# A change to a kernel

A Trainium2 kernel in raw Bass. Each change is traced through the code before it is run; then its result is given, and at the end why.

## The inputs

From the reference program:

~~~python
D_MODEL = 1024
BATCH = 1
SEQ = 256
DEPTH = 4
CTX_LEN = 256
GRID_W = 64
N_MIXERS = 3
EPS = 1e-6
NA_HEADS = 16
NA_HEAD_DIM = D_MODEL // NA_HEADS
NA_KH = 8
NA_KW = 16
NA_SCALE = NA_HEAD_DIM ** -0.5
RET_HEADS = 4
RET_QK_DIM = D_MODEL // RET_HEADS
RET_V_DIM = 2 * D_MODEL // RET_HEADS
RET_CHUNK = 128
ROPE_BASE = 10000.0
CONV_WIDTH = 31
FFN_HIDDEN = 2816
FFN_CONV_WIDTH = 3
N_NA_LAYERS = (DEPTH + 2) // 3
N_RET_LAYERS = (DEPTH + 1) // 3
N_CONV_LAYERS = DEPTH // 3
kernel_name = 'hybrid_na_retnet_conformer_dit'
F32 = jnp.float32
_drawn_inputs = setup_inputs
def setup_inputs(seed: int = 0) -> dict:
    key = jax.random.key(seed)
    ks = iter(jax.random.split(key, 48))
    D = D_MODEL
    def nrm(shape, scale):
        return jax.random.normal(next(ks), shape, F32) * scale
    base_logit = jnp.log(jnp.power(2.0, 5.0 + jnp.arange(RET_HEADS, dtype=F32)) - 1.0)
    return {
        'x': nrm((BATCH, SEQ, D), 1.0),
        'c': nrm((BATCH, D), 1.0),
        'ctx': nrm((BATCH, CTX_LEN, D), 1.0),
        'c_ctx': nrm((D,), 1.0),
        'ada_w': nrm((DEPTH, D, 6 * D), D ** -0.5),
        'ada_b': nrm((DEPTH, 6 * D), 0.02),
        'norm_mix': 1.0 + nrm((DEPTH, D), 0.1),
        'norm_ffn': 1.0 + nrm((DEPTH, D), 0.1),
        'na_w_qkv': nrm((N_NA_LAYERS, D, 3 * D), D ** -0.5),
        'na_w_o': nrm((N_NA_LAYERS, D, D), D ** -0.5),
        'na_q_gain': 1.0 + nrm((N_NA_LAYERS, NA_HEAD_DIM), 0.1),
        'na_k_gain': 1.0 + nrm((N_NA_LAYERS, NA_HEAD_DIM), 0.1),
        'na_rpb': nrm((N_NA_LAYERS, NA_HEADS, 2 * NA_KH - 1, 2 * NA_KW - 1), 0.1),
        'ret_w_q': nrm((N_RET_LAYERS, D, RET_HEADS * RET_QK_DIM), D ** -0.5),
        'ret_w_k': nrm((N_RET_LAYERS, D, RET_HEADS * RET_QK_DIM), D ** -0.5),
        'ret_w_v': nrm((N_RET_LAYERS, D, RET_HEADS * RET_V_DIM), D ** -0.5),
        'ret_w_g': nrm((N_RET_LAYERS, D, RET_HEADS * RET_V_DIM), D ** -0.5),
        'ret_w_o': nrm((N_RET_LAYERS, RET_HEADS * RET_V_DIM, D), (RET_HEADS * RET_V_DIM) ** -0.5),
        'ret_gn_gain': 1.0 + nrm((N_RET_LAYERS, RET_HEADS * RET_V_DIM), 0.1),
        'ret_decay_logit': base_logit + nrm((N_RET_LAYERS, 2, RET_HEADS), 0.1),
        'cv_w_pw1': nrm((N_CONV_LAYERS, D, 2 * D), D ** -0.5),
        'cv_b_pw1': nrm((N_CONV_LAYERS, 2 * D), 0.02),
        'cv_w_dw': nrm((N_CONV_LAYERS, CONV_WIDTH, D), CONV_WIDTH ** -0.5),
        'cv_b_dw': nrm((N_CONV_LAYERS, D), 0.02),
        'cv_ln_g': 1.0 + nrm((N_CONV_LAYERS, D), 0.1),
        'cv_ln_b': nrm((N_CONV_LAYERS, D), 0.02),
        'cv_w_pw2': nrm((N_CONV_LAYERS, D, D), D ** -0.5),
        'cv_b_pw2': nrm((N_CONV_LAYERS, D), 0.02),
        'ffn_w_up': nrm((DEPTH, D, 2 * FFN_HIDDEN), D ** -0.5),
        'ffn_w_dw': nrm((DEPTH, FFN_CONV_WIDTH, FFN_HIDDEN), FFN_CONV_WIDTH ** -0.5),
        'ffn_b_dw': nrm((DEPTH, FFN_HIDDEN), 0.02),
        'ffn_w_down': nrm((DEPTH, FFN_HIDDEN, D), FFN_HIDDEN ** -0.5),
    }
def setup_inputs(seed=0):
    import zlib
    import numpy as np
    out = dict(_drawn_inputs(seed))
    spreads = {}
    factors = {'na_q_gain': 4.091,
     'na_k_gain': 4.361,
     'na_rpb': 8.0,
     'cv_b_pw1': 8.0,
     'cv_b_dw': 8.0,
     'cv_ln_b': 8.0,
     'cv_b_pw2': 6.909,
     'ffn_b_dw': 3.375}
    for name, (base, spread) in spreads.items():
        noise = np.random.default_rng([zlib.crc32(name.encode()), seed]).standard_normal(out[name].shape)
        drawn = base * np.exp(spread * noise) if base else spread * noise
        out[name] = __import__('jax').numpy.asarray(drawn.astype(out[name].dtype))
    for name, factor in factors.items():
        out[name] = (out[name] * factor).astype(out[name].dtype)
    return out
~~~

## The kernel

This version passes the check below. Parts that the changes do not touch are left out, as marked.

~~~python
from contextlib import ExitStack
import numpy as np
import concourse.bass as bass
from concourse import mybir
F32 = mybir.dt.float32
F32R = mybir.dt.float32r
ALU = mybir.AluOpType
ACT = mybir.ActivationFunctionType
AX = mybir.AxisListType.X
P = 128
D = 1024
C = D // P
CTX = 256
SEQ = 256
T = CTX + SEQ
# ... lines 16 to 25 left out
NA_KW = 16
# ... lines 27 to 30 left out
RET_QK = D // RET_HEADS
RET_V = 2 * D // RET_HEADS
# ... lines 33 to 40 stand in the diff
FFN_H = 2816
FC = FFN_H // P
DOWN = (8, 8, 6)
SLOTS = 4
LEAD = 3
GROUP = 8 * P
# ... lines 47 to 50 left out
ADA_QK = 4
ADA_FIRST = ADA_START + ADA_QK
QUAD = P // 4
COND_SLOTS = 3
# ... lines 55 to 64 left out
class Step:
    def __init__(self, first, per=0, i=0):
        self.first, self.per, self.i = first, per, i
        self.slot = first % SLOTS
        self.n = first + per * i
        self.lap = first // SLOTS + (per // SLOTS) * i
    def ahead(self, k):
        return Step(self.first + k, self.per, self.i)
# ... lines 73 to 75 left out
    for layer in range(DEPTH):
        p = {"mix": group, "mix_tile": tile, "mix_ready": ready}
# ... lines 78 to 112 left out
        self.last = layer == DEPTH - 1
# ... lines 114 to 136 left out
def peeled(engine, count):
    yield 0, True
    if count > 1:
# ... lines 140 to 146 stand in the diff
        def sb(name, shape, dt=F32):
            return ctx.enter_context(nc.sbuf_tensor(name, shape, dt))
        def sem(name):
            return ctx.enter_context(nc.semaphore(name))
        X = sb("X", [P, C, T])
        Hhi = sb("Hhi", [P, C, T], F32R)
        Hlo = sb("Hlo", [P, C, T], F32R)
        Whi = sb("Whi", [P, SLOTS, GROUP], F32R)
        with nc.sbuf_tensor("raw", [P, SLOTS, GROUP], F32) as raw:
            pass
        Wlo = sb("Wlo", [P, SLOTS, GROUP], F32R)
        with nc.sbuf_tensor("scores_lo", [P, 6, T], F32R) as scores_lo:
# ... lines 159 to 167 left out
        scale = sb("scale", [P, 2, C, 2])
# ... lines 169 to 178 left out
        cvf = csilu[:, :, :].rearrange("p c r -> p (c r)")[:, 0:C * CONV_W].rearrange("p (c w) -> p c w", w=CONV_W)
        fff = sb("fff", [P, DEPTH, FC, 4])
        one = sb("one", [P, P])
        one_head = sb("one_head", [P, P])
        ident = sb("ident", [P, P])
# ... lines 184 to 192 left out
        def region(*tensors):
            with ExitStack() as stack:
                return [stack.enter_context(nc.sbuf_tensor(n, s, dt)) for n, s, dt in tensors]
# ... lines 196 to 220 left out
        Ahi_all, Vhi, Vlo = region(("Ahi", [P, 2 * C, T], F32R), ("Vhi", [P, TB, 2 * D], F32R),
                                   ("Vlo", [P, TB, 2 * D], F32R))
        OT, = region(("OT", [P, RET_VC, T], F32))
        Yhi, Ylo = region(("Yhi", [P, RET_VC, T], F32R), ("Ylo", [P, RET_VC, T], F32R))
        _, rope_t = region(("ret_skip", [P, 2 * C * T + 2 * TB * 2 * D], F32), ("rope_t", [P, 4, SEQ], F32))
        A = [[hb[:, 0, :], square[:, 0, :], square[:, 1, :]], [hb[:, 1, :], root[:, :], total[:, :]]]
        Ahi = [[Ahi_all[:, j, :] for j in (2 * h, 2 * h + 1, C + 2 * h)] for h in range(RET_HEADS)]
# ... lines 228 to 239 stand in the diff
        ada_used = sem("ada_used")
        v_made = sem("v_made")
# ... lines 242 to 248 left out
        raw_loaded = [sem(f"raw_loaded{s}") for s in range(SLOTS)]
# ... lines 250 to 254 left out
        weights_used = sem("weights_used")
        tile_free = sem("tile_free")
# ... lines 257 to 314 left out
        gate_silu = sem("gate_silu")
        y_made = sem("y_made")
# ... lines 317 to 326 stand in the diff
        pool_begun = sem("pool_begun")
        product_made = sem("product_made")
        pool_added = sem("pool_added")
        conv_done = sem("conv_done")
# ... lines 331 to 348 left out
        LN_SQUARES = [total[:, :], square[:, 0, :], square[:, 1, :], hb[:, 0, :],
                      root[:, :], hb[:, 1, :], square[:, 0, :], square[:, 1, :]]
# ... lines 351 to 358 stand in the diff
            return 1 + 2 * (C - 1) + 2 * (HALVED[r] == 2) if r else 0
        def sum_first(r):
# ... lines 361 to 396 left out
        def _(sp):
            for src, dst in FIRST_CONSTS:
                full = dst[tuple(slice(None) for _ in dst.shape)]
                sp.dma_start(full, src).then_inc(first_loaded, 16)
            for nth, piece in enumerate(FIRST_SLICES):
                if nth == 2:
                    for s in range(SLOTS):
                        sp.dma_start(raw[:, s, :], weights[s, :, :]).then_inc(raw_loaded[s], 16)
                for q in range(4 * piece, 4 * piece + 4):
                    sp.dma_start(ada_raw[:, q, :], ada[q, :, :]).then_inc(first_ada[q], 16)
            def load_ada(n):
                if n:
                    sp.wait_ge(ada_used, n)
                for q in range(4):
                    sp.dma_start(ada_ring[:, q, :], ada[4 * (ADA_START + n) + q, :, :]).then_inc(ada_loaded[q], 16)
            def refill(first, laps):
                with sp.Fori(0, laps) as i:
                    for s in range(SLOTS):
# ... lines 415 to 427 stand in the diff
            last = layers[-1]
            sp.wait_ge(tile_free, FREE0 + last["down_tile"] + C)
            sp.dma_start(out, X[:, :, XT]).then_inc(out_stored, 16)
            sp.wait_ge(out_stored, 16)
        @block.gpsimd
        def _(pool):
# ... lines 434 to 437 left out
            def add_square(r, nth, c, tok):
                g.tensor_tensor(square[:, c % 2, tok], X[:, c, tok], X[:, c, tok], ALU.mult).then_inc(sum_step, 1)
                pool.wait_ge(sum_step, sum_first(r) + 2 + 2 * nth)
                g.tensor_tensor(total[:, tok], total[:, tok], square[:, c % 2, tok], ALU.add).then_inc(sum_step, 1)
            def scale_weights(n, per=0, i=0):
                pool.wait_ge(cond_weighed, weighed(n) + per * i)
                w = cond_w[:, n % COND_SLOTS, :]
                g.tensor_tensor(w, w, cond[:, 0, :], ALU.mult).then_inc(cond_scaled, 1)
            def after_residual(r, tile0, tok):
                clear_total(r, tok)
                whole = C - 1 - (HALVED[r] == 2)
                for c in range(whole):
                    pool.wait_ge(tile_free, FREE0 + tile0 + 1 + c)
                    add_square(r, c, c, tok)
                if whole == C - 2:
                    pool.wait_ge(ctx_added, ctx_first(r) + 1)
                    add_square(r, whole, whole, CT)
                    pool.wait_ge(tile_free, FREE0 + tile0 + 1 + whole)
                    add_square(r, whole + 1, whole, XT)
            def pairs_staged(layer):
# ... lines 458 to 462 left out
                for half in range(2):
                    if half:
                        pool.wait_ge(rel_ready, 2 * j + 1)
                    for par in range(2):
                        for a in range(6):
                            at = (j * NA_HEADS + some * half) * RPB_H * RPB_W + (a + 5 - par) * RPB_W - 48
                            src = bass.AP(rpb.tensor, at, [[1, GRID_W], [RPB_H * RPB_W, some], [1, GRID_W]])
                            dst = rel_in[:, :, :].rearrange("p (h a) k -> p h a k", a=6)
                            g.dma_start(dst[64 * par:64 * par + 64, :, a, :], src).then_inc(rel_loaded, 16)
# ... lines 472 to 484 left out
                for n, (i, par, b) in enumerate(h.units):
                    if b < 2:
                        pool.wait_ge(inverted, h.u0 // 2 + n // 2 + 1)
                        g.tensor_scalar(prob[n % 6][:, CT], prob[n % 6][:, CT], rinv[:, n // 2 % 4, par:par + 1], None,
                                        ALU.mult).then_inc(narrow_scaled, 1)
# ... lines 490 to 498 left out
            for layer, p in enumerate(layers):
# ... lines 500 to 502 left out
                    out_tile = p["mix_tile"] + 24
                elif layer % 3 == 1:
                    def add(dst, a0, b0):
                        return g.tensor_tensor(dst, decay_t[:, 0, a0:a0 + CTX], decay_t[:, 1, b0:b0 + CTX], ALU.add)
                    for h in range(RET_HEADS):
# ... lines 508 to 513 left out
                        for b, (left, right) in enumerate((((P, 3 * P), (3 * P, P)), ((0, 2 * P), (2 * P, 0)),
# ... lines 515 to 517 left out
                            add(A[h % 2][b][:, CT], *left).then_inc(mask_made, 1)
                            add(A[h % 2][b][:, XT], *right).then_inc(mask_made, 1)
                    pool.wait_ge(ret_out, 3 * RET_HEADS)
# ... lines 521 to 529 stand in the diff
                            pool.wait_ge(product_made, i + 1)
                            if n == 0:
                                pool.wait_ge(pool_begun, c + 1)
                            else:
                                pool.wait_ge(pool_added, i)
                            g.tensor_tensor(pooled[:, c % 2, :], pooled[:, c % 2, :], products[:, i % PRODUCTS, :],
# ... lines 536 to 542 left out
                    out_tile = p["mix_tile"] + 16
# ... lines 544 to 551 left out
        def _(pe):
# ... lines 553 to 564 left out
            def tile(index, static, groups, hi, lo, tok, ready=None):
                pe.wait_ge(tile_free, index + 1)
                dst, k, count = bank[static % 4], 0, sum(n for _, n in groups)
                for st, n in groups:
                    pe.wait_ge(lo_split, st.n + 1)
                    for q in range(n):
                        if ready:
                            pe.wait_ge(ready[0], ready[1] + k + 1)
                        last = three(dst[:, tok], st, slice(P * q, P * q + P), hi[:, k, tok], lo[:, k, tok],
                                     k == 0, k == count - 1)
                        k += 1
                    last.then_inc(weights_used, 1)
            def two_tiles(index, steps, tok, ready):
                pe.wait_ge(tile_free, index + 2)
                pe.wait_ge(lo_split, steps[1].n + 1)
                for k in range(C):
                    pe.wait_ge(h_ready, ready + k + 1)
                    for m in range(2):
                        last = three(bank[m][:, tok], steps[m], slice(P * k, P * k + P), Hhi[:, k, tok],
                                     Hlo[:, k, tok], k == 0, k == C - 1)
                        if k == C - 1:
                            last.then_inc(weights_used, 1)
            def three_tiles(index, steps, ready, r):
# ... lines 588 to 592 left out
                pe.wait_ge(tile_free, index + 2)
                pe.wait_ge(lo_split, steps[1].n + 1)
# ... lines 595 to 614 left out
            def last_halves(index, tiles, groups, hi, lo, r):
# ... lines 616 to 625 left out
                done = 0
                for m in tiles:
                    k = 0
                    for st, n in groups[m]:
                        for q in range(n):
# ... lines 631 to 636 left out
                            k, done = k + 1, done + 1
# ... lines 638 to 689 left out
                pe.wait_ge(tile_free, p["mix_tile"] + 4)
# ... lines 691 to 727 left out
            def na(layer, p):
# ... lines 729 to 735 left out
                for nth, tok in ((0, ALL), (1, XT if last_layer else ALL)):
                    for i, first in ((0, True), (1, False)) if layer == 0 else peeled(pe, 2):
                        steps = [Step(p["mix"] + 8 * nth + m, 4, i) for m in range(4)]
# ... lines 739 to 749 left out
                            three_tiles(p["mix_tile"], steps[:3], p["mix_ready"], 2 * layer)
# ... lines 751 to 753 left out
                                tile(p["mix_tile"] + k, m, [(steps[m], C)], Hhi, Hlo, tok)
# ... lines 755 to 806 left out
                        pe.wait_ge(tile_free, FREE0 + p["mix_tile"] + 2 * C + TB)
                    if s == 1:
                        pe.wait_ge(tile_free, FREE0 + p["mix_tile"] + 2 * C + 2 * TB)
# ... lines 810 to 823 left out
                    tile(p["mix_tile"] + 24 + m, m, groups[m], Hhi, Hlo, tok)
                if not last_layer:
                    last_halves(p["mix_tile"] + 28, (2, 3), groups[4:], Hhi, Hlo, 1)
            def retention(p):
                for i, first in peeled(pe, 4):
                    if first:
                        three_tiles(p["mix_tile"], [Step(p["mix"] + m) for m in range(3)], p["mix_ready"], 2)
                    for m in range(3 if first else 0, 4):
                        tile(p["mix_tile"] + m + 4 * i, m, [(Step(p["mix"] + m, 4, i), C)], Hhi, Hlo, ALL)
                tokens_major(p["v"], 4, p["mix_tile"] + 16)
                pe.wait_ge(rope_step, 17)
                def scores(h):
                    for kb in range(TB):
                        if h and kb < 3:
                            pe.wait_ge(weighted, 3 * (h - 1) + kb + 1)
                        elif h == 0 and kb in (0, 2):
                            pe.wait_ge(tile_free, FREE0 + p["mix_tile"] + (28 if kb == 0 else 29))
                        dst = bank[kb][:, :] if kb < 2 else bank[2][:, CTX * (kb - 2):CTX * (kb - 1)]
# ... lines 842 to 846 left out
                def mix_values(h):
                    for kb in range(TB):
                        pe.wait_ge(score_lo, 3 * h + min(kb, 2) + 1)
                        for b in range(0 if kb < 2 else 2, TB):
                            if h and kb == 0:
                                pe.wait_ge(gn_done, TB * (h - 1) + b + 1)
                            if h == 0 and kb == 0 and b == 0:
                                pe.wait_ge(tile_free, FREE0 + p["mix_tile"] + 32)
                            at = P * b if kb < 2 else CTX * (kb - 2) + P * (b - 2)
                            hi, lo = (a[min(kb, 2)][:, at:at + P] for a in (Ahi[h], Alo[h % 2]))
# ... lines 857 to 870 left out
                            tile(p["mix_tile"] + 32 + m, m, [(Step(p["g"] + m), C)], Hhi, Hlo, ALL)
                    mix_values(h)
                tile(p["mix_tile"] + 34, 2, [(Step(p["g"] + 2), C)], Hhi, Hlo, ALL)
# ... lines 874 to 882 left out
                        tile(p["mix_tile"] + 32 + m + 4 * i, m, [(Step(p["g"] + m, 4, i), C)], Hhi, Hlo, ALL)
                groups = [[(Step(p["o"] + 2 * m), 8), (Step(p["o"] + 2 * m + 1), 8)] for m in range(C)]
                for m in range(C - 1):
                    tile(p["mix_tile"] + 48 + m, m, groups[m], Yhi, Ylo, ALL,
                         (tile_free, FREE0 + p["mix_tile"] + 32) if m == 0 else None)
                last_halves(p["mix_tile"] + 52, (3,), groups[4:], Yhi, Ylo, 3)
            def conv(p):
                def gated(c):
                    steps = [Step(p["mix"] + 2 * c + m) for m in range(2)]
                    if c == 0:
                        three_tiles(p["mix_tile"], steps + [steps[1].ahead(1)], p["mix_ready"], 4)
                    else:
                        for m in range(1 if c == 1 else 0, 2):
                            tile(p["mix_tile"] + 2 * c + m, 2 * c + m, [(steps[m], C)], Hhi, Hlo, ALL)
# ... lines 897 to 912 stand in the diff
                        for i in range(n_added * C - PE_ADDS, n_added * C):
                            pe.wait_ge(product_made, i + 1)
                            last = t.matmul(bank[6 + k][:, :], ident[:, :], products[:, i % PRODUCTS, :],
                                            start=False, stop=i == n_added * C - 1)
                    last.then_inc(conv_done, 1)
# ... lines 918 to 923 left out
                for c in range(C):
                    if c + 1 < C:
                        gated(c + 1)
# ... lines 927 to 933 stand in the diff
                        keep_warm(3)
                    mean_of(c)
                keep_warm(26)
                for n, (done, count, part) in enumerate(((ln_added, 3, total), (ln_added_too, 2, root),
                                                         (ln_square, C, LN_SQUARES[C - 1]))):
                    pe.wait_ge(done, count)
                    for b in range(TB):
                        last = t.matmul(bank[5][:, 2 * b:2 * b + 2], part[:, P * b:P * b + P], one[:, 0:2],
                                        start=n == 0 and b == 0, stop=n == 2 and b == TB - 1)
                last.then_inc(ln_used, 1)
                keep_warm(6)
                pe.wait_ge(ln_diagonal, 1)
                t.matmul(bank[4][:, :], one[:, :], diagonal[:, :], start=True, stop=True).then_inc(ln_spread, 1)
                keep_warm(14)
                groups = [[(Step(p["o"] + m), C)] for m in range(C)]
                for i, first in ((0, True), (1, False)):
                    if first:
                        two_tiles(p["mix_tile"] + 16, [Step(p["o"] + m) for m in range(2)], ALL, p["o_ready"])
                    for m in range(2 if first else 0, 4 if first else 2):
                        tile(p["mix_tile"] + 16 + m + 4 * i, m, groups[m if first else 4 + m], Hhi, Hlo, ALL)
                last_halves(p["mix_tile"] + 20, (2, 3), groups[4:], Hhi, Hlo, 5)
            def ffn(layer, p):
# ... lines 956 to 963 left out
                for i, first in peeled(pe, FC // 2):
                    steps = [Step(p["up"] + m, 4, i) for m in range(4)]
# ... lines 966 to 1004 left out
        def _(act):
            a = nc.scalar
            def split_group(st):
                act.wait_ge(raw_loaded[st.slot], 16 * (st.lap + 1))
                a.activation(Whi[:, st.slot, :], raw[:, st.slot, :], ACT.Copy).then_inc(hi_split, 1)
            def split(st):
                st = st.ahead(LEAD)
                if not isinstance(st.n, int) or st.n < n_groups:
                    split_group(st)
# ... lines 1014 to 1065 left out
            def na(layer, p):
# ... lines 1067 to 1122 left out
                def exponentials(n):
# ... lines 1124 to 1128 left out
                    a.activation(prob[n % 6][:, keys], bank[n % 4][:, keys], ACT.Exp, bias=peak[:, n % 4:n % 4 + 1],
                                 scale=1.0 if b < 2 else -1.0, accum_out=psum_p[:, n // 2 % 4, par:par + 1]).then_inc(exped, 1)
# ... lines 1131 to 1154 left out
            def retention(p):
                act.wait_ge(weights_used, p["mix"])
                act.dma_start(cos_sin[:, :, :], rope).then_inc(cos_loaded, 16)
                act.dma_start(cvf, cv_filter).then_inc(cos_loaded, 16)
                act.wait_ge(lg_step, 2)
                a.activation(small[:, 1, :], small[:, 0, :], ACT.Exp, scale=-1.0).then_inc(lg_step, 1)
# ... lines 1161 to 1165 left out
                for i in bodies(act, 2):
                    for y in range(2):
                        for quarter in range(4):
                            split(Step(p["v"] + 4 * y + quarter, 8, i))
                        act.wait_ge(weights_used, Step(p["v"] + 4 * y + 3, 8, i).n + 1)
# ... lines 1171 to 1174 left out
                def decays(h):
                    act.wait_ge(dist_loaded, 16 * (h + 1))
                    for way in range(2):
                        lg = log_gamma[:, RET_HEADS * way + h:RET_HEADS * way + h + 1]
                        a.activation(decay_t[:, way, :], decay_t[:, way, :], ACT.Exp, scale=lg).then_inc(decayed, 1)
                def high_scores(h):
                    act.wait_ge(ret_scored, 3 * h + 3)
                    for b in range(3):
                        act.wait_ge(weighted, 3 * h + b + 1)
                        a.activation(Ahi[h][b], A[h % 2][b], ACT.Copy).then_inc(score_hi, 1)
# ... lines 1185 to 1197 left out
                for c in range(RET_VC):
                    act.wait_ge(gn_turned, c + 1)
                    a.activation(OT[:, c, :], bank[4 + c % 4][:, :], ACT.Copy).then_inc(ot_copied, 1)
                a.preload_act_table(ACT.Silu)
                for i, first in peeled(act, 4):
                    for m in range(4):
                        st = Step(p["g"] + m, 4, i)
                        act.wait_ge(weights_used, st.n + 1)
# ... lines 1206 to 1209 left out
                        a.activation(Yhi[:, m + 4 * i, :], ring[m], ACT.Copy).then_inc(y_hi, 1)
                a.preload_act_table(ACT.Sqrt)
# ... lines 1212 to 1230 stand in the diff
                    act.wait_ge(weights_used, steps[1].n + 1)
                    a.activation(glu_s[:, k, :], bank[2 * k + 1][:, :], ACT.Sigmoid,
                                 bias=cvb[:, 1, c:c + 1]).then_inc(glu_sigmoid, 1)
                    if c == 0:
# ... lines 1235 to 1251 stand in the diff
                        if n == 0:
                            if c >= 2:
                                act.wait_ge(taps_summed, c - 1)
                            a.activation(pooled[:, k, :].rearrange("p (s n) -> p s n", s=2), window, ACT.Copy, scale=w)\
                                .then_inc(pool_begun, 1)
                            continue
                        i = n_added * c + n - 1
                        if i >= PRODUCTS:
# ... lines 1260 to 1267 stand in the diff
                    if c >= 6:
                        act.wait_ge(ln_added, c - 5)
                    a.activation(LN_SQUARES[c], Wc[:, c, :], ACT.Square).then_inc(ln_square, 1)
                act.wait_ge(ln_used, 1)
                a.activation(token_root[:, :], bank[5][:, 0:2 * TB], ACT.Sqrt, bias=eps[:, :], scale=1.0 / D)\
                    .then_inc(ln_root, 1)
                a.preload_act_table(ACT.Silu)
                for c in range(C):
                    act.wait_ge(ln_scaled, c + 1)
                    a.activation(hb[:, c % 2, :], hb[:, c % 2, :], ACT.Silu, bias=cvb[:, 4, c:c + 1],
                                 scale=cvb[:, 3, c:c + 1]).then_inc(ln_silu, 1)
                    act.wait_ge(ln_silu, c + 1)
                    a.activation(Hhi[:, c, :], hb[:, c % 2, :], ACT.Copy).then_inc(h_hi, 1)
# ... lines 1281 to 1283 left out
            def ffn(layer, p):
# ... lines 1285 to 1290 left out
                for i in bodies(act, FC // 2):
                    for m in range(4):
                        split(Step(p["up"] + m, 4, i))
                        k = m // 2
                        act.wait_ge(tile_free, FREE0 + p["up_tile"] + m + 1 + 4 * i)
                        if m % 2 == 0:
                            a.activation(cv[:, k, tok], cv[:, k, tok], ACT.Gelu_apprx_tanh).then_inc(gelu_done, 1)
                        else:
                            a.activation(Ghi[:, k + 2 * i, tok], cv[:, k, tok], ACT.Copy).then_inc(g_hi, 1)
# ... lines 1300 to 1349 left out
        def _(dve):
# ... lines 1351 to 1355 left out
            def split(st):
                st = st.ahead(LEAD)
                if not isinstance(st.n, int) or st.n < n_groups:
                    split_group(st)
            mod_slices = mod[:, :, :, :].rearrange("p l c s -> p (l c) s")
            bias_slices = bias_ada[:, :, :].rearrange("p l c -> p (l c)")
            def weigh(n, scratch, per=0, i=0, follows=True):
                slot = n % COND_SLOTS
# ... lines 1364 to 1375 left out
            def cond_store(n, per=0, i=0):
                slot, k = n % COND_SLOTS, 4 * ADA_FIRST + n
# ... lines 1378 to 1633 left out
            def retention(p):
# ... lines 1635 to 1644 left out
                for i in bodies(dve, 4):
                    for k in range(2):
# ... lines 1647 to 1657 left out
                        v.tensor_copy(QKr[:, j + 1, CT], second[:, CT]).then_inc(tile_free, 1)
                        dve.wait_ge(tile_free, FREE0 + p["mix_tile"] + 2 * k + 2 + 4 * i)
# ... lines 1660 to 1664 left out
                for i in bodies(dve, 2):
                    for y in range(2):
                        for quarter in range(4):
                            split(Step(p["v"] + 4 * y + quarter, 8, i))
                        for b in range(TB):
                            dve.wait_ge(ret_v_hi, TB * y + b + 1 + 2 * TB * i)
                            at = bass.ts(2 * i + y, 512)
                            v.tensor_tensor(Vlo[:, b, at], bank[V_BANKS[y][b]][:, :], Vhi[:, b, at].bitcast(F32),
                                            ALU.subtract).then_inc(tile_free, 1)
                def weighted_scores(h):
                    for b in range(3):
                        dve.wait_ge(ret_scored, 3 * h + b + 1)
                        dve.wait_ge(mask_made, 6 * h + 2 * b + 2)
                        v.scalar_tensor_tensor(A[h % 2][b], bank[b][:, :], RET_QK ** -0.5, A[h % 2][b],
                                               ALU.mult, ALU.mult).then_inc(weighted, 1)
# ... lines 1680 to 1684 left out
                for h in range(RET_HEADS):
# ... lines 1686 to 1698 left out
                    for b in range(TB):
                        v.tensor_scalar(On[:, b, RET_V * h:RET_V * (h + 1)], bank[4 + b][:, :], mv[:, b, 0:1],
                                        sd4[:, b:b + 1], ALU.subtract, ALU.mult).then_inc(gn_done, 1)
                    if h == 2:
                        split(Step(p["g"]))
                for i, first in peeled(dve, 4):
                    for m in range(4):
                        dve.wait_ge(gate_silu, m + 1 + 4 * i)
                        v.scalar_tensor_tensor(ring[m], OT[:, m + 4 * i, :], gn[:, bass.ds(m + 4 * i, 1)],
                                               ring[m], ALU.mult, ALU.mult).then_inc(y_made, 1)
# ... lines 1709 to 1712 left out
                        v.tensor_tensor(Ylo[:, m + 4 * i, :], ring[m], Yhi[:, m + 4 * i, :].bitcast(F32),
                                        ALU.subtract).then_inc(tile_free, 1)
                projected(1, 0, p["o"], 2, ALL, lambda m: ())
            def conv(p):
                sums = [bank[b][:, :].rearrange("p (s n) -> p s n", s=2) for b in (4, 5)]
                z4 = odd[:, :, :].rearrange("p k (s n) -> p k s n", s=2)
                inside = slice(CONV_PAD, CONV_PAD + CTX)
                def add_pe_taps(c):
                    dve.wait_ge(conv_done, c + 1)
                    dve.wait_ge(tap_done, (len(taps) + 1) * (c + 1))
                    v.scalar_tensor_tensor(odd[:, c % 2, :], bank[6 + c % 2][:, :], cvb[:, 2, c:c + 1], odd[:, c % 2, :],
                                           ALU.add, ALU.add).then_inc(pe_taps_in, 1)
                    dve.wait_ge(pe_taps_in, c + 1)
# ... lines 1726 to 1739 stand in the diff
                    if c == 0:
                        split(steps[0])
                    dve.wait_ge(tile_free, FREE0 + p["mix_tile"] + 2 * c + 1)
                    dve.sem_inc(tile_free, 1)
                    done = (len(taps) + 1) * c
                    for n, tap in enumerate(taps):
                        w = cvf[:, c, tap:tap + 1]
                        acc = sums[n % 2]
                        if n < 2:
                            v.tensor_scalar(acc, U[:, k, :, tap:tap + CTX], w, None, ALU.mult).then_inc(tap_done, 1)
                        else:
                            dve.wait_ge(tap_done, done + n - 1)
# ... lines 1752 to 1764 stand in the diff
                add_pe_taps(C - 1)
                dve.wait_ge(ln_stat, 1)
                for c in range(C):
                    v.tensor_tensor(Wc[:, c, :], Wc[:, c, :], bank[0][:, :], ALU.subtract).then_inc(ln_centred, 1)
# ... lines 1769 to 1785 left out
                for c in range(C):
                    if c >= 2:
                        dve.wait_ge(h_ready, p["o_ready"] + c - 1)
                    v.tensor_tensor(hb[:, c % 2, :], Wc[:, c, :], bank[4][:, :], ALU.mult).then_inc(ln_scaled, 1)
# ... lines 1790 to 1792 left out
                def biased_out(c, src, tok):
                    dve.wait_ge(tile_free, FREE0 + p["mix_tile"] + 16 + c - 1)
                    v.tensor_scalar(glu_s[:, c % 2, tok], src[:, tok], cvb[:, 5, c:c + 1], None, ALU.add)\
                        .then_inc(cv_y, 1)
                for c in range(C - 2):
                    st = Step(p["o"] + c)
                    dve.wait_ge(weights_used, st.n + 1)
# ... lines 1800 to 1803 left out
                def add(c, src, half, hs, done):
                    if half == 0:
                        dve.wait_ge(tile_free, FREE0 + p["mix_tile"] + 16 + c - 1)
# ... lines 1807 to 1811 left out
            def ffn(layer, p):
# ... lines 1813 to 1815 left out
                for i, first in peeled(dve, FC // 2):
                    for m in range(4):
                        st = Step(p["up"] + m, 4, i)
                        k, j = m // 2, m // 2 + 2 * i
                        dve.wait_ge(weights_used, st.n + 1)
                        if m % 2 == 0:
# ... lines 1822 to 1825 left out
                            v.tensor_scalar(c3, u3, f[:, 0, 1:2], f[:, 0, 3:4], ALU.mult, ALU.add).then_inc(ffn_tap, 1)
                            dve.wait_ge(ffn_tap, 2 * FC * layer + 2 * k + 1 + 4 * i)
                            v.scalar_tensor_tensor(c3[:, :, 1:], u3[:, :, :-1], f[:, 0, 0:1], c3[:, :, 1:],
                                                   ALU.mult, ALU.add).then_inc(ffn_tap, 1)
                            dve.wait_ge(ffn_tap, 2 * FC * layer + 2 * k + 2 + 4 * i)
                            v.scalar_tensor_tensor(c3[:, :, :-1], u3[:, :, 1:], f[:, 0, 2:3], c3[:, :, :-1],
                                                   ALU.mult, ALU.add).then_inc(tile_free, 1)
# ... lines 1833 to 1846 left out
            dve.sem_inc(tile_free, FREE0)
# ... lines 1848 to 1889 left out
def _stream(a):
    parts = []
    for layer in range(DEPTH):
# ... lines 1893 to 1904 left out
        up = _whole(a["ffn_w_up"][layer]).reshape(2, FC, P, GROUP).transpose(1, 0, 2, 3)
        parts.append(up.reshape(-1, P, GROUP))
        down = _tile_groups(a["ffn_w_down"][layer])
        down = np.pad(down, ((0, 0), (0, 0), (0, 24 - FC), (0, 0)))
        parts.append(down.reshape(C, P, 3, GROUP).transpose(0, 2, 1, 3).reshape(-1, P, GROUP))
    return np.concatenate(parts)
# ... lines 1911 to 1916 stand in the diff
    inside = (col[None, :] >= start[:, None]) & (col[None, :] < start[:, None] + NA_KW)
    na_mask = np.tile(np.where(inside, 0.0, -FAR), (2, 1)).astype(np.float32)
    t = np.arange(SEQ)
    n_freq = RET_QK // 4
    inv = np.power(np.float32(10000.0), -np.arange(n_freq, dtype=np.float32) / np.float32(n_freq)).astype(np.float32)
    ang = np.concatenate([(t // GRID_W).astype(np.float32)[None, :] * inv[:, None],
# ... lines 1923 to 1934 left out
def kernel(**inputs):
# ... lines 1936 to 1939 left out
    arrays = {
# ... lines 1941 to 1946 left out
        "gain": _per_feature(np.stack([a["norm_mix"], a["norm_ffn"]], axis=1)),
        "na_gain": np.tile(np.stack([a["na_q_gain"], a["na_k_gain"]], axis=1), (1, 1, 2)).transpose(2, 0, 1),
        "rpb": a["na_rpb"][..., ::-1],
        "decay": np.broadcast_to(a["ret_decay_logit"][0].reshape(1, -1), (P, 2 * RET_HEADS)),
        "gn_gain": _per_feature(a["ret_gn_gain"][0]),
# ... lines 1952 to 1957 stand in the diff
    }
    arrays = {k: np.ascontiguousarray(v) for k, v in arrays.items()}
    nc = bacc.Bacc("TRN2", target_bir_lowering=False, num_devices=1)
    aps = {k: nc.dram_tensor(f"in_{k}", v.shape, mybir.dt.from_np(v.dtype), kind="ExternalInput").ap()
# ... lines 1962 to 1967 left out
~~~

## The check

Each version is built for the chip and then run in the instruction-level simulator with its race detector on. The run must end, and the outputs must be finite and agree with the reference within bounds. A version can fail by a data race, a semaphore race, a deadlock, NaN or inf, wrong values, a read of memory that it has not written, or a refusal by the build. The simulator fills memory that was never written with NaN and refuses most reads of bytes that still belong to an earlier tile. The race detector takes semaphore waits and drains, with what follows from them, as order. Queue order serves between TensorE's matmuls and transposes, except in the row-tile case below; on another engine it does not order a compute instruction's write after an earlier compute instruction's read, whatever the distance. It also counts as data races, when nothing orders them, two engines on one PSUM bank and 32-partition quadrant, reads included; two matmuls from different row tiles of one tiling mode into one bank and quadrant; and two Pool instructions in which different Q7 cores both read or both write the same 16 partitions, the cores being counted from each operand's start partition. A wait on an engine's compute instruction covers its earlier compute instructions. Most reads of SBUF or PSUM bytes last written under another tensor's name are refused, padding included.

## Change 1, to the kernel above

~~~diff
--- before.py
+++ after.py
@@ -33,8 +33,9 @@
 RET_VC = 2 * D // P
 DIST_W = 5 * P
 CONV_W = 31
-PE_TAPS = 7
-POOL_EDGE = 5
+QUADS = 3
+PE_TAPS = 4 * QUADS
+EDGES = (5, 4)
 PRODUCTS = 6
 PE_ADDS = 4
 CONV_PAD = CONV_W // 2
@@ -140,7 +141,7 @@
         with engine.Fori(1, count) as i:
             yield i, False
 def build(nc, x, ada, weights, ada_in, ada_bias, gain, na_gain, rpb, na_mask, rope, decay, dist, gn_gain,
-          cv_bias, cv_filter, ffn_filter, ones, head_ones, identity, out):
+          cv_bias, cv_filter, quad, ffn_filter, ones, head_ones, identity, out):
     layers, n_groups = plan()
     ctx = ExitStack()
     with ctx:
@@ -228,12 +229,15 @@
         Alo = [[scores_lo[:, j, :] for j in (0, 3, 4)], [scores_lo[:, j, :] for j in (1, 5, 2)]]
         ring = [hb[:, 0, :], hb[:, 1, :], square[:, 0, :], square[:, 1, :]]
         prob = ring + [root[:, :], total[:, :]]
-        U, Uhi, Ulo, odd, Wc, glu_s, Dhi, Dlo, w_hi, w_lo, one_d, pooled, products = region(
-            ("U", [P, 2, 2, CTX + 2 * CONV_PAD], F32), ("Uhi", [P, 2, 2, CTX + 2 * CONV_PAD], F32R),
-            ("Ulo", [P, 2, 2, CTX + 2 * CONV_PAD], F32R), ("odd", [P, 2, T], F32), ("Wc", [P, C, T], F32),
-            ("glu_s", [P, 2, T], F32), ("Dhi", [P, 2, PE_TAPS, P], F32R), ("Dlo", [P, 2, PE_TAPS, P], F32R),
-            ("w_hi", [P, C, PE_TAPS], F32R), ("w_lo", [P, C, PE_TAPS], F32R), ("one_d", [P, P], F32),
-            ("pooled", [P, 2, T], F32), ("products", [P, PRODUCTS, T], F32))
+        SPAN = CTX + 4 * (QUADS - 1)
+        U, odd, Wc, glu_s, one_d, pooled, products, shifted, taps_diagonal, quad_in = region(
+            ("U", [P, 2, 2, CTX + 2 * CONV_PAD], F32), ("odd", [P, 2, T], F32), ("Wc", [P, C, T], F32),
+            ("glu_s", [P, 2, T], F32), ("one_d", [P, P], F32),
+            ("pooled", [P, 2, T], F32), ("products", [P, PRODUCTS, T], F32),
+            ("shifted", [P, 2, 4, 2, SPAN], F32), ("taps_diagonal", [P, C, 4 * QUADS, QUAD], F32),
+            ("quad_in", [P, C * 4 * QUADS + QUAD], F32))
+        quad_w = quad_in[:, 0:C * 4 * QUADS].rearrange("p (c w) -> p c w", c=C)
+        quad_one = quad_in[:, C * 4 * QUADS:]
         bank = [ctx.enter_context(nc.psum_tensor(f"bank{b}", [P, 512], F32)) for b in range(8)]
         first_ada = [sem(f"first_ada{s}") for s in range(16)]
         ada_loaded = [sem(f"ada_loaded{s}") for s in range(4)]
@@ -317,10 +321,9 @@
         y_hi = sem("y_hi")
         glu_sigmoid = sem("glu_sigmoid")
         pads_cleared = sem("pads_cleared")
-        filter_split = sem("filter_split")
+        quad_loaded = sem("quad_loaded")
         diag_made = sem("diag_made")
-        u_hi = sem("u_hi")
-        u_lo = sem("u_lo")
+        u_shifted = sem("u_shifted")
         tap_done = sem("tap_done")
         taps_summed = sem("taps_summed")
         pe_taps_in = sem("pe_taps_in")
@@ -351,8 +354,9 @@
         FREE0 = 4
         mid = CONV_W // 2
         pe_first = mid - PE_TAPS // 2
-        pe_taps = list(range(pe_first, pe_first + PE_TAPS))
-        pool_taps = [*range(POOL_EDGE), *range(CONV_W - POOL_EDGE, CONV_W)]
+        COPIES = 16 * 16
+        pe_taps = range(pe_first, pe_first + PE_TAPS)
+        pool_taps = [*range(EDGES[0]), *range(CONV_W - EDGES[1], CONV_W)]
         taps = [k for k in range(CONV_W) if k not in pe_taps and k not in pool_taps]
         n_added = len(pool_taps) - 1
         def sum_steps(r):
@@ -415,13 +419,33 @@
                         sp.wait_ge(weights_used, first + s + 1 + SLOTS * i)
                         sp.dma_start(raw[:, s, :], weights[first + SLOTS + s + SLOTS * i, :, :])\
                             .then_inc(raw_loaded[s], 16)
+            def shift_copies(p, c):
+                if c >= 2:
+                    sp.wait_ge(conv_done, c - 1)
+                sp.wait_ge(tile_free, FREE0 + p["mix_tile"] + 2 * c + 1)
+                for g in range(4):
+                    for n in range(4):
+                        sp.dma_start(shifted[QUAD * n:QUAD * (n + 1), c % 2, g, :, :],
+                                     U[QUAD * g:QUAD * (g + 1), c % 2, :, pe_first + n:pe_first + n + SPAN])\
+                            .then_inc(u_shifted, 16)
+            def refill_and_shift(p):
+                for n in range(2 * C):
+                    sp.wait_ge(weights_used, p["mix"] + n + 1)
+                    st = Step(p["mix"] + n + SLOTS)
+                    sp.dma_start(raw[:, st.slot, :], weights[st.n, :, :]).then_inc(raw_loaded[st.slot], 16)
+                    if n % 2:
+                        shift_copies(p, n // 2)
             load_ada(0)
             for layer, p in enumerate(layers):
+                done = 0
                 if layer == 0:
                     for n in range(1, ADA_QK):
                         refill(p["mix"] + SLOTS * (n - 1), 1)
                         load_ada(n)
-                done = SLOTS * (ADA_QK - 1) if layer == 0 else 0
+                    done = SLOTS * (ADA_QK - 1)
+                if layer % 3 == 2:
+                    refill_and_shift(p)
+                    done = 2 * C
                 refill(p["mix"] + done, (p["up"] - p["mix"] - done) // SLOTS)
                 refill(p["up"], FC // 2)
                 refill(p["down"], (p["end"] - p["down"]) // SLOTS - (layer == DEPTH - 1))
@@ -521,9 +545,15 @@
                     out_tile = p["mix_tile"] + 48
                 else:
                     pool.wait_ge(norm_summed, upto(r, XT))
-                    for t in (U, Uhi, Ulo):
-                        g.memset(t[:, :, :, 0:CONV_PAD].bitcast(F32), 0.0).then_inc(pads_cleared, 1)
-                        g.memset(t[:, :, :, CTX + CONV_PAD:].bitcast(F32), 0.0).then_inc(pads_cleared, 1)
+                    g.dma_start(quad_in[:, :], quad).then_inc(quad_loaded, 16)
+                    g.memset(U[:, :, :, 0:CONV_PAD], 0.0).then_inc(pads_cleared, 1)
+                    g.memset(U[:, :, :, CTX + CONV_PAD:], 0.0).then_inc(pads_cleared, 1)
+                    pool.wait_ge(quad_loaded, 16)
+                    for c in range(C):
+                        g.tensor_tensor(taps_diagonal[:, c, :, :],
+                                        quad_one.unsqueeze(1).to_broadcast([P, 4 * QUADS, QUAD]),
+                                        quad_w[:, c, :].unsqueeze(2).to_broadcast([P, 4 * QUADS, QUAD]), ALU.mult)\
+                            .then_inc(diag_made, 1)
                     for c in range(C):
                         for n in range(n_added - (PE_ADDS if c == C - 1 else 0)):
                             i = n_added * c + n
@@ -897,16 +927,16 @@
                 def taps_of(c):
                     k = c % 2
                     pe.wait_ge(diag_made, c + 1)
-                    pe.wait_ge(u_lo, c + 1)
+                    pe.wait_ge(u_shifted, COPIES * (c + 1))
                     if c >= 2:
                         pe.wait_ge(taps_summed, c - 1)
-                    for n, tap in enumerate(pe_taps):
-                        window = slice(tap, tap + CTX)
-                        hi, lo = Uhi[:, k, :, window], Ulo[:, k, :, window]
-                        dst = bank[6 + k][:, :].rearrange("p (s n) -> p s n", s=2)
-                        t.matmul(dst, Dhi[:, k, n, :], hi, start=n == 0, stop=False)
-                        t.matmul(dst, Dhi[:, k, n, :], lo, start=False, stop=False)
-                        last = t.matmul(dst, Dlo[:, k, n, :], hi, start=False, stop=n == PE_TAPS - 1 and c < C - 1)
+                    for n in range(QUADS):
+                        for g in range(4):
+                            strip = slice(QUAD * g, QUAD * (g + 1))
+                            last = t.matmul(bank[6 + k][strip, :].rearrange("p (s n) -> p s n", s=2),
+                                            taps_diagonal[:, c, QUADS * g + n, :],
+                                            shifted[:, k, g, :, 4 * n:4 * n + CTX],
+                                            start=n == 0, stop=n == QUADS - 1 and c < C - 1)
                     if c == C - 1:
                         for done in range(3):
                             mean_of(done)
@@ -927,7 +957,7 @@
                     taps_of(c)
                 def keep_warm(count):
                     for n in range(count):
-                        t.matmul(bank[2][:, :], Dhi[:, 0, 0, :], Dhi[:, 0, 0:4, :].rearrange("p n q -> p (n q)"),
+                        t.matmul(bank[2][:, :], one[:, :], shifted[:, 0, 0, :, 0:CTX],
                                  start=True, stop=True)
                 for c in range(3, C):
                     if c == C - 1:
@@ -1212,19 +1242,8 @@
                 for m in range(2 * C - 2):
                     split(Step(p["o"] + m))
             def conv(p):
-                def diagonals(c):
-                    if c >= 2:
-                        act.wait_ge(conv_done, c - 1)
-                    for n in range(PE_TAPS):
-                        a.activation(Dhi[:, c % 2, n, :], ident[:, :], ACT.Identity,
-                                     scale=w_hi[:, c, n:n + 1].bitcast(F32))
-                        last = a.activation(Dlo[:, c % 2, n, :], ident[:, :], ACT.Identity,
-                                            scale=w_lo[:, c, n:n + 1].bitcast(F32))
-                    last.then_inc(diag_made, 1)
                 a.preload_act_table(ACT.Sigmoid)
                 act.wait_ge(cos_loaded, 32)
-                a.activation(w_hi[:, :, :], cvf[:, :, pe_first:pe_first + PE_TAPS], ACT.Copy).then_inc(filter_split, 1)
-                act.wait_ge(filter_split, 2)
                 for c in range(C):
                     k = c % 2
                     steps = [Step(p["mix"] + 2 * c + m) for m in range(2)]
@@ -1235,17 +1254,9 @@
                         split(steps[0])
                     act.wait_ge(tile_free, FREE0 + p["mix_tile"] + 2 * c + 1)
                     if c == 0:
-                        act.wait_ge(pads_cleared, 6)
-                    if c >= 2:
-                        act.wait_ge(conv_done, c - 1)
-                    a.activation(Uhi[:, k, :, CONV_PAD:CONV_PAD + CTX], U[:, k, :, CONV_PAD:CONV_PAD + CTX],
-                                 ACT.Copy).then_inc(u_hi, 1)
-                    if c == 0:
-                        diagonals(0)
+                        act.wait_ge(pads_cleared, 2)
                     for m in range(1 if c == 0 else 0, 2):
                         split(steps[m])
-                    if c == 1:
-                        diagonals(1)
                     for n, tap in enumerate(pool_taps):
                         window = U[:, k, :, tap:tap + CTX]
                         w = cvf[:, c, tap:tap + 1]
@@ -1260,8 +1271,6 @@
                             act.wait_ge(pool_added, i - PRODUCTS + 1)
                         a.activation(products[:, i % PRODUCTS, :].rearrange("p (s n) -> p s n", s=2), window, ACT.Copy,
                                      scale=w).then_inc(product_made, 1)
-                    if 0 < c < C - 1:
-                        diagonals(c + 1)
                 a.preload_act_table(ACT.Sqrt)
                 for c in range(C):
                     act.wait_ge(ln_centred, c + 1)
@@ -1726,14 +1735,13 @@
                     dve.wait_ge(pool_added, n_added * (c + 1) - (PE_ADDS if c == C - 1 else 0))
                     v.tensor_tensor(Wc[:, c, :], odd[:, c % 2, :], pooled[:, c % 2, :], ALU.add).then_inc(taps_summed, 1)
                 v.tensor_scalar(one_d[:, :], one[:, :], 1.0 / D, None, ALU.mult)
-                dve.wait_ge(filter_split, 1)
-                v.tensor_tensor(w_lo[:, :, :], cvf[:, :, pe_first:pe_first + PE_TAPS], w_hi[:, :, :].bitcast(F32),
-                                ALU.subtract).then_inc(filter_split, 1)
-                dve.wait_ge(pads_cleared, 6)
+                dve.wait_ge(pads_cleared, 2)
                 for c in range(C):
                     k = c % 2
                     steps = [Step(p["mix"] + 2 * c + m) for m in range(2)]
                     dve.wait_ge(glu_sigmoid, c + 1)
+                    if c >= 2:
+                        dve.wait_ge(u_shifted, COPIES * (c - 1))
                     pair = glu_s[:, k, :].rearrange("p (s n) -> p s n", s=2)
                     v.scalar_tensor_tensor(U[:, k, :, inside], bank[2 * k][:, :].rearrange("p (s n) -> p s n", s=2),
                                            cvb[:, 0, c:c + 1], pair, ALU.add, ALU.mult).then_inc(tile_free, 1)
@@ -1752,13 +1760,9 @@
                             v.scalar_tensor_tensor(z4[:, k, :, :] if n == len(taps) // 2 * 2 - 1 else acc,
                                                    U[:, k, :, tap:tap + CTX], w, acc, ALU.mult, ALU.add)\
                                 .then_inc(tap_done, 1)
-                        if n == 1:
-                            dve.wait_ge(u_hi, c + 1)
-                            v.tensor_tensor(Ulo[:, k, :, inside], U[:, k, :, inside],
-                                            Uhi[:, k, :, inside].bitcast(F32), ALU.subtract).then_inc(u_lo, 1)
-                        if n == (1 if c == 1 else 3) and c or n == 8:
-                            split(steps[1 if n == 8 else 0])
-                        if n == 11 and c:
+                        if n == (1 if c == 1 else 3) and c or n == 6:
+                            split(steps[1 if n == 6 else 0])
+                        if n == 8 and c:
                             add_pe_taps(c - 1)
                     dve.wait_ge(tap_done, done + len(taps))
                     v.tensor_tensor(odd[:, k, :], odd[:, k, :], bank[4][:, :], ALU.add).then_inc(tap_done, 1)
@@ -1911,6 +1915,11 @@
 def _per_feature(v):
     v = v.reshape(v.shape[:-1] + (-1, P))
     return np.moveaxis(v, -1, 0)
+def _quads(w):
+    first = CONV_W // 2 - PE_TAPS // 2
+    taps = w[first:first + PE_TAPS].reshape(QUADS, 4, C, 4, QUAD)
+    taps = taps.transpose(1, 4, 2, 3, 0).reshape(P, C * 4 * QUADS)
+    return np.concatenate([taps, np.tile(np.eye(QUAD, dtype=np.float32), (4, 1))], axis=1)
 def _constants():
     col = np.arange(GRID_W)
     start = np.clip(col - NA_KW // 2, 0, GRID_W - NA_KW)
@@ -1952,6 +1961,7 @@
         "cv_bias": _per_feature(np.stack([a["cv_b_pw1"][0, :D], a["cv_b_pw1"][0, D:], a["cv_b_dw"][0],
                                           a["cv_ln_g"][0], a["cv_ln_b"][0], a["cv_b_pw2"][0]])),
         "cv_filter": _per_feature(a["cv_w_dw"][0]).transpose(0, 2, 1),
+        "quad": _quads(a["cv_w_dw"][0]),
         "ffn_filter": _per_feature(np.concatenate([a["ffn_w_dw"], a["ffn_b_dw"][:, None]], axis=1))
         .transpose(0, 1, 3, 2),
         **_constants(),
~~~

### Trace

1. The diff, hunk by hunk.
   - Constants: `QUADS = 3`, `PE_TAPS` 7 to 12, `EDGES = (5, 4)`.
   - `build` gains `quad`.
   - Region: drops `Uhi, Ulo, Dhi, Dlo, w_hi, w_lo`; adds `shifted`, `taps_diagonal`, `quad_in`.
   - Semaphores: `quad_loaded` and `u_shifted` replace `filter_split`, `u_hi`, `u_lo`.
   - Tap lists and `COPIES = 16 * 16`.
   - SP: `shift_copies`, `refill_and_shift`, changed `done`.
   - Pool: DMA of `quad`, two memsets, eight products into `taps_diagonal`.
   - PE: `taps_of` becomes 3 x 4 matmuls into 32-partition strips of `bank[6 + k]`; `keep_warm` gets new operands.
   - ACT: `diagonals`, `w_hi` and the `Uhi` copy go.
   - DVE: `w_lo` and `Ulo` go, a `u_shifted` wait is added, split points move.
   - Host: `_quads` and the `"quad"` array.

2. Tap lists. `pe_first` = 15 - 6 = 9, so PE takes 9..20. Pool takes 0..4 and 27..30, nine taps. DVE keeps 5..8 and 21..26, ten taps. 12 + 9 + 10 = 31, with none doubled. `n_added` = 8. On the last c, Pool adds i = 56..59 and PE adds 60..63. ACT's last product, i = 63, waits for `pool_added` 58, below the final 60.

3. Does the host layout match the indices? The reshape is (n, j, c, g, q) and the transpose gives (j, q, c, g, n): partition 32j+q, column 12c + 3g + n. PE reads `taps_diagonal[:, c, QUADS * g + n, :]`, which agrees. `shifted[32j+q, k, g]` holds U of partition 32g+q starting at 9+j, and the window at 4n gives tap 9+j+4n. The largest U index is 12+264 = 276 of 286, and the largest window end is 8+256 = 264 = `SPAN`. `quad_one` is the 32 x 32 identity four times, so the contraction sums the four j for channel 32g+q. The values are right.

4. PE operands and PSUM. Each matmul has K=128 and M=32, with output at start partition 0, 32, 64 or 96. Those are column tiles with one full row tile, so the row-tile rule is not touched. `start=n == 0` clears has_written per bank and written quadrant, as the Trainium skill's PSUM page states, so g=1's start does not clear g=0's bits. On c=7 the later `ident` matmuls with `start=False` find all four quadrants set. The `taps_summed` wait still protects the bank from DVE's read.

5. `keep_warm` reads `one` and `shifted[:, 0, 0, :, 0:CTX]`, [128, 2, 256], into `bank[2][:, :]`, [128, 512]. The element counts agree at 512; whether the builder wants equal ranks is not printed. It runs after `taps_of(7)`, whose wait of 256*8 = 2048 is the total of all copies, so those bytes are landed and no copy follows.

6. Space. Removed: 9152 + 14336 + 448 = 23936 bytes. Added: 16896 + 12288 + 512 = 29696. The conv region is then 46048 + 29696 = 75744 bytes. The retention region with `Ahi`, `Vhi`, `Vlo` takes 32768 + 65536 = 98304, so the maximum does not grow through this.

7. Pool. The `quad_in` DMA follows `norm_summed`, as do the memsets. `quad_loaded` 16 comes from a single DMA. The products have their two inputs and output in SBUF on all partitions, so each core stays on its own 16. PE waits for `diag_made` c+1. `pads_cleared` now gets two increments, and both waits say 2.

8. Removed waits. DVE's wait on `filter_split` used to stand after ACT's `cos_loaded` 32, which guards `cvf`. DVE now waits for `glu_sigmoid` before it reads the filter, and the ACT instruction behind that follows `act.wait_ge(cos_loaded, 32)`. The filter read remains ordered. No printed wait on `u_hi`, `u_lo` or `filter_split` is left over.

9. DVE loop. With ten taps, n = 9 goes to `z4`, from `sums[1]`; n = 8 closes bank 4. `tap_done` advances by 11 per c and every threshold uses `len(taps) + 1`. The splits at n = 6 and the `add_pe_taps` at n = 8 are inside 0..9. `odd` slot k was read in the trip before, and the closing `tap_done` wait there covers that read.

10. Deadlock? SP at trip n waits for `weights_used` of mix+n+1, loads group n+4, and after odd n copies c = n//2. `shift_copies(c)` needs U(c), so gated(c), whose last group 2c+1 was loaded at n = 2c-3. U(c) needs copies of c-2, already issued. `conv_done` c-1 means `taps_of(c-2)`, which PE issues before gated(c). For c = 3: groups 6, 7 loaded at n = 2, 3, copies of 1 issued, `taps_of(1)` issued before gated(3). No cycle. `done = 16` leaves two laps of four for the eight `o` groups.

11. `u_shifted` itself. Sixteen DMAs per c each add 16, all on this one semaphore. Writer: `.then_inc(u_shifted, 16)`. Waits: PE `COPIES * (c + 1)`, DVE `COPIES * (c - 1)`. Can copies of c+1 be in flight before copies of c have ended? For c = 0, SP issues 16 DMAs, then n = 2 and n = 3 wait for `weights_used` only, then `shift_copies(1)` waits for `tile_free` of U(1). U(1) needs gated(1), which PE issues before `taps_of(0)`, and the DVE guard is `if c >= 2`. So nothing in that chain waits for copies of 0.

12. Therefore `taps_of(0)`'s wait for 256 can be met by, say, 15 DMAs of c=0 and one of c=1. The Trainium skill's DMA page says that completion is not FIFO per issuing engine, that early engine completions of a later DMA can fill the count, and that each in-flight slot wants its own semaphore. The raw weights keep that form: one `raw_loaded[s]` per slot.

13. A middle trip. Copies of c=3 wait for `conv_done` 2, so `taps_of(1)` and 512 on the semaphore; copies of c=2 may still run. PE's wait of 768 for c=2 can again take increments of c=3. DVE's wait of 256 before U(2) can be met with a copy of c=0 still reading U slot 0. At c=7 the wait of 2048 is exact. So intermediate waits are ambiguous, and the data accesses behind them, PE's reads of `shifted` and DVE's write of U, hang on the same ambiguity.

14. Weighing. Layout, counts, PSUM, space and progress close. The fault is the shared `u_shifted` across two generations of copies, present on every schedule in the structure of the waits. Its first form is a wait that different increments can meet; a data race on `shifted` or U is the consequence. The remaining doubts are a detector that takes one queue's DMAs as ordered, in which case it would pass, and the rank question of step 5. The forecast is a semaphore race on `u_shifted`, met at the first PE or DVE wait on it.

Verdict before the run: it fails with a semaphore race (chance of passing: 27 in 100).

### Result

The version failed with a semaphore race.

~~~text
SemaphoreRace: PE (I-7302) waits for semaphore $207 u_shifted >= 256, which can be met by SP (I-426) (incremented it to 16), SP (I-427) (incremented it to 32), SP (I-428) (incremented it to 48), SP (I-429) (incremented it to 64), SP (I-430) (incremented it to 80), SP (I-431) (incremented it to 96), SP (I-432) (incremented it to 112), SP (I-433) (incremented it to 128), SP (I-434) (incremented it to 144), SP (I-435) (incremented it to 160), SP (I-436) (incremented it to 176), SP (I-437) (incremented it to 192), SP (I-438) (incremented it to 208), SP (I-439) (incremented it to 224), SP (I-440) (incremented it to 240), SP (I-441) (incremented it to 256) and also by SP (I-427) (incremented it to 32), SP (I-428) (incremented it to 48), SP (I-429) (incremented it to 64), SP (I-430) (incremented it to 80), SP (I-431) (incremented it to 96), SP (I-432) (incremented it to 112), SP (I-433) (increm
~~~

## Trying a fix

Steps 11 to 13 found it: the message's PE wait I-7302, `u_shifted` >= 256, is `taps_of(0)`; its alternative set omits I-426 before the text is cut. Each `shifted` slot needs its own semaphore, which also mends the DVE waits.

~~~diff
--- before.py
+++ after.py
@@ -324,5 +324,5 @@
         quad_loaded = sem("quad_loaded")
         diag_made = sem("diag_made")
-        u_shifted = sem("u_shifted")
+        u_shifted = [sem(f"u_shifted{k}") for k in range(2)]
         tap_done = sem("tap_done")
         taps_summed = sem("taps_summed")
@@ -428,5 +428,5 @@
                         sp.dma_start(shifted[QUAD * n:QUAD * (n + 1), c % 2, g, :, :],
                                      U[QUAD * g:QUAD * (g + 1), c % 2, :, pe_first + n:pe_first + n + SPAN])\
-                            .then_inc(u_shifted, 16)
+                            .then_inc(u_shifted[c % 2], 16)
             def refill_and_shift(p):
                 for n in range(2 * C):
@@ -928,5 +928,5 @@
                     k = c % 2
                     pe.wait_ge(diag_made, c + 1)
-                    pe.wait_ge(u_shifted, COPIES * (c + 1))
+                    pe.wait_ge(u_shifted[k], COPIES * (c // 2 + 1))
                     if c >= 2:
                         pe.wait_ge(taps_summed, c - 1)
@@ -1742,5 +1742,5 @@
                     dve.wait_ge(glu_sigmoid, c + 1)
                     if c >= 2:
-                        dve.wait_ge(u_shifted, COPIES * (c - 1))
+                        dve.wait_ge(u_shifted[k], COPIES * (c // 2))
                     pair = glu_s[:, k, :].rearrange("p (s n) -> p s n", s=2)
                     v.scalar_tensor_tensor(U[:, k, :, inside], bank[2 * k][:, :].rearrange("p (s n) -> p s n", s=2),
~~~

On one slot, copies of c + 2 follow `conv_done` c + 1, hence PE's wait for c. DVE's wait before U(c) precedes the `tile_free` increment that lets copies of c start. Both counts are then exact, 256 per generation. One more semaphore restores the number before change 1. No wait is added, so no new cycle arises. A second fault hidden by the first remains possible, likely in the new overlay, but the printed orderings close. Chance of passing: 85 in 100.

The patched version passed the check.

The run confirms that the four edited lines remove the race, and no second fault showed; the forecast's fault in the new overlay did not appear. The patched version was not run on a chip. The patch cures the fault: both waits now count complete generations of one slot. It adds no wait and keeps the overlap of both slots' copies and the whole change, at the cost of one more semaphore.

## Why change 1 failed

The Trainium skill's DMA page gives the rule: DMAs of one issuer need not complete in order, so slots in flight together need separate semaphores. Among equal DMA increments such as these, an increment outside a wait's count is safe only if ordered after that wait or after the counted increments. Before the change, compute instructions on ACT and DVE raised `u_hi` and `u_lo`. A chip could be harmed: PE may read `shifted` before a copy of c = 0 has landed. Change 1 was not run on a chip.

The trace in hindsight. Steps 11 and 12 decided it, and step 13 rightly extends it to DVE's wait before U(2). The first result settles the doubt in step 14 for these waits: the detector does not count the increments of these DMAs of one queue on their shared semaphore as landing in order. The passing run settles the rank doubt of step 5, since the operands of `keep_warm` were accepted. In the patched version the wait behind those reads of slot 0 is that of `taps_of(6)`, for 1024 on its own semaphore. Steps 10 and 11 leaned on PE's issue order, in which trip c issues `gated(c + 1)` and then `taps_of(c)`; those lines are printed. Step 3 is off by one in a detail: 276 is the exclusive end of the slice of U, so the largest index read is 275, and its conclusion stands.

To carry over. When DMAs of several generations share one counting semaphore, check for each wait whether a later DMA's increment is ordered after that wait or after the increments that it counts. Where it is ordered after neither, order the later DMAs, or give each slot its own semaphore and check that the generations of one slot are so ordered.
